# A change to a kernel

A Trainium2 kernel in Tile. Each change is traced through the code before it is run; then its result is given, and at the end why.

## The inputs

From the reference program:

~~~python
D_MODEL = 2048
BATCH = 1
SEQ = 256
DEPTH = 1
N_HEADS_A = 16
HEAD_DIM_A = 128
Q_RANK = 512
KV_RANK = 256
N_HEADS_IDX = 16
HEAD_DIM_IDX = 64
TOP_K_MAX = 256
Q_BLOCK = 128
N_BUCKETS = 32
MAX_DISTANCE = 128
SSM_EXPAND = 2
D_INNER = SSM_EXPAND * D_MODEL
SSM_HEAD_DIM = 64
N_HEADS_B = D_INNER // SSM_HEAD_DIM
SSM_GROUPS = 8
D_STATE = 128
CONV_WIDTH = 4
CHUNK = 128
D_XBC = D_INNER + 2 * SSM_GROUPS * D_STATE
D_FF = ((8 * D_MODEL // 3 + 255) // 256) * 256
IN_SPLITS = (Q_RANK, KV_RANK, HEAD_DIM_IDX, N_HEADS_IDX, D_INNER, D_XBC, N_HEADS_B, D_MODEL, D_MODEL)
D_IN_PROJ = sum(IN_SPLITS)
EPS = 1e-6
kernel_name = "hybrid_dsa_ssd_gated_block"
~~~

The reference program's inputs, by name, type and shape:

~~~text
x: float32 [1, 256, 2048]
c: float32 [1, 2048]
w_ada: float32 [1, 2048, 12288]
b_ada: float32 [1, 12288]
norm1_g: float32 [1, 2048]
w_in: float32 [1, 2048, 15248]
cq_norm_g: float32 [1, 512]
ckv_norm_g: float32 [1, 256]
kidx_norm_g: float32 [1, 64]
kidx_norm_b: float32 [1, 64]
w_uq: float32 [1, 512, 2048]
w_iq: float32 [1, 512, 1024]
w_uk: float32 [1, 256, 2048]
w_uv: float32 [1, 256, 2048]
rel_bias: float32 [32, 16]
conv_w: float32 [1, 4, 6144]
conv_b: float32 [1, 6144]
dt_bias: float32 [1, 64]
a_log: float32 [1, 64]
d_skip: float32 [1, 64]
ssm_norm_g: float32 [1, 4096]
w_proj_a: float32 [1, 2048, 2048]
w_proj_b: float32 [1, 4096, 2048]
w_out: float32 [1, 2048, 2048]
norm2_g: float32 [1, 2048]
w_gate: float32 [1, 2048, 5632]
w_up: float32 [1, 2048, 5632]
w_down: float32 [1, 5632, 2048]
final_g: float32 [2048]
~~~

## The kernel

This version passes the check below. Parts that the changes do not touch are left out, as marked.

~~~python
from collections import deque
from contextlib import ExitStack
import concourse.bass as bass
import concourse.tile as tile
from concourse import mybir
from concourse._compat import with_exitstack
from concourse.masks import make_identity
F32 = mybir.dt.float32
F32R = mybir.dt.float32r
AF = mybir.ActivationFunctionType
ALU = mybir.AluOpType
PSUM = bass.MemoryType.PSUM
DRAM = bass.MemoryType.DRAM
P = 128
NACC = 4
NRES = 8
ZLEAD = 9
NWARM = 14
NCYC = 3
AHEAD = 2
BG = (4, 8, 8, 24, 4)
SSD_LAG = 3
OUTC = ((0, 1), (1, 2), (2, 4), (12, 14), (4, 6), (6, 8), (14, 16), (8, 10), (10, 12))
OUTP = 12
PARTS = (2, 3, 4, 4, 3)
NS = 40
L = 256
D = 2048
KT = D // P
NH = 16
FF = 5632
FT = FF // P
LEAD1 = 2048 // (2048 // (256 * PARTS[0]) * 128)
SEEDED = (1, 2)
EPS = 1e-6
NEG = -1e30
LOW = -2e38
GONE = -3e38
C_C, C_N1, C_BADA, C_CQ, C_CKV, C_CW, C_CB, C_SSM, C_N2, C_FIN = 0, 16, 32, 128, 132, 134, 326, 374, 406, 422
NCOLS = 438
@with_exitstack
def hybrid_block_kernel(
    ctx: ExitStack,
    tc: tile.TileContext,
    x,
    cols,
    rows,
    dskip,
    relb,
    onehot,
    ada1,
    ada2,
    w_s,
    w_z,
    w_iq,
    w_att,
    w_pa,
    w_ssm,
    w_pb,
    w_out,
    w_gu,
    w_dn,
    out,
):
    nc = tc.nc
    act, dve, pool, pe = nc.scalar, nc.vector, nc.gpsimd, nc.tensor
    def open_pool(stack, name, bufs=1, space=None, side=None):
        kw = {} if space is None else {"space": space}
        if side:
            kw["side"] = side
        if name in ("pa1", "pa2", "pb1", "pb2", "pc", "pf", "psa", "pss", "pa"):
            kw["reuse_waits"] = "tile"
        return stack.enter_context(tc.tile_pool(name=name, bufs=bufs, **kw))
    cst = open_pool(ctx, "cst")
    wp = open_pool(ctx, "wp", 3)
    hp = open_pool(ctx, "hp")
    tmp = open_pool(ctx, "tmp", 2)
    stl, str_ = ExitStack(), ExitStack()
    ctx.callback(stl.close)
    ctx.callback(str_.close)
    pcy = open_pool(stl, "pcy", 1, PSUM, "left")
    cyc = [pcy.tile([P, 2, L], F32, name=f"cyc{i}") for i in range(NCYC)]
    pres = open_pool(str_, "pres", 1, PSUM, "right")
    res = [pres.tile([P, 2, L], F32, name=f"res{i}") for i in range(NRES // 2)]
    banks = {"side": open_pool(stl, "pss0", 1, PSUM, "left")}
    def open_side():
        str_.close()
        banks["side"] = open_pool(str_, "pss", 8 - NACC, PSUM, "right")
    def open_acc():
        stl.close()
        banks["acc"] = open_pool(stl, "psa", NACC, PSUM, "left")
# ... lines 92 to 95 left out
    def ps_side(name):
        return banks["side"].tile([P, 512], F32, tag="ps", name=name)
# ... lines 98 to 103 left out
    def load_to(n):
        while state["loaded"] < min(n, len(entries)):
            e = state["loaded"]
            if e < LEAD1:
                raw = part[:, 8 * e + 8 : 8 * e + 16].rearrange("p a b -> p (a b)")
            elif e < state["nx"] and e % 6 == 3:
                raw = px.tile([P, 2048], F32, tag="rawx", name=f"raw{e}")
            elif e < state["nl"] and e % 6 == 4:
                raw = part[:, 0:8].rearrange("p a b -> p (a b)")
            elif e < state["nl"] and e % 6 == 5:
                raw = rawy
            else:
                raw = wp.tile([P, 2048], F32, tag="raw", name=f"raw{e}")
            src = entries[e][0]
            nc.sync.dma_start(raw[:, : src.shape[1]], src)
            raws[e] = raw
            state["loaded"] += 1
    def process_to(n):
        while state["done"] <= n:
            e = state["done"]
            load_to(max(LEAD1 + 4, e + (6 if e + 6 < state["nl"] else 4 if e + 4 < state["nx"] else 3)))
            entries[e][1](raws.pop(e))
            state["done"] += 1
    def advance():
        for _ in range(len(gens)):
            g = gens.popleft()
            try:
                next(g)
                gens.append(g)
            except StopIteration:
                pass
# ... lines 135 to 139 left out
    def drain():
        while gens or serial:
            advance()
    class Job:
        def __init__(self, src, fn, pre=None, ticks=1, tk=False, piece=2048):
            self.piece = piece
            self.fn, self.pre, self.ticks, self.tk = fn, pre, ticks, tk
            self.first = False
            self.entry = len(entries)
            entries.append((src, self.split))
        def split(self, raw):
            self.wh = wp.tile([P, 16, P], F32R, tag="wh", name=f"wh{self.entry}")
            self.wl = wp.tile([P, 16, P], F32R, tag="wl", name=f"wl{self.entry}")
            whf = self.wh.rearrange("p a b -> p (a b)")
            wlf = self.wl.rearrange("p a b -> p (a b)")
            n = self.piece
            for c in range(0, 2048, n):
                o = slice(c, c + n)
                act.activation(whf[:, o], raw[:, o], AF.Copy)
                dve.tensor_tensor(wlf[:, o], raw[:, o], whf[:, o].bitcast(F32), op=ALU.subtract)
    jobs = []
    def flush():
        while deferred:
            deferred.popleft()[1]()
    def run_jobs():
        for i, job in enumerate(jobs):
            flush()
            if job.first and job.pre:
                job.pre()
            process_to(jobs[min(i + AHEAD, len(jobs) - 1)].entry)
            if job.pre and not job.first:
                job.pre()
            state["job"] = i
            job.fn(job.wh, job.wl)
            while deferred and deferred[0][0] < i:
                deferred.popleft()[1]()
            for _ in range(1 if job.tk else job.ticks):
                advance()
    def mm3(acc, wh, wl, rhs, first, last):
        if acc.shape[1] > L:
            pe.matmul(acc, wh, rhs, start=first, stop=last)
            pe.matmul(acc[:, :L], wl, rhs[:, :L], start=False, stop=last, skip_group_check=True)
            return
        pe.matmul(acc, wh, rhs[:, :L], start=first, stop=False)
        pe.matmul(acc, wh, rhs[:, L:], start=False, stop=False)
        pe.matmul(acc, wl, rhs[:, :L], start=False, stop=last)
    accs = {}
    def product_jobs(key, srcs, order, rhs, post, pre=None, ticks=1, pref=None, wide=False, narrow=()):
        count, seen = {}, {}
        for m, _ in order:
            count[m] = count.get(m, 0) + 1
        def body(part):
            def fn(wh, wl):
                for t, (m, k) in enumerate(part):
                    n = seen.get(m, 0)
                    if n == 0:
                        if pref:
                            pref(m)
                        while deferred and len(deferred) + len(accs) >= NACC:
                            deferred.popleft()[1]()
                        accs[key, m] = banks["acc"].tile([P, 512], F32, tag="acc", name=f"acc_{key}_{m}")
                        if not wide or m in narrow:
                            accs[key, m] = accs[key, m][:, :L]
                    acc = accs[key, m]
                    mm3(acc, wh[:, t], wl[:, t], rhs(k), n == 0, n == count[m] - 1)
                    if t < 15 and (t + 1) * ticks // 16 > t * ticks // 16:
                        advance()
                    seen[m] = n + 1
                    if n == count[m] - 1:
                        del accs[key, m]
                        deferred.append((state["job"], lambda m=m, acc=acc: post(m, acc)))
            return fn
        for g, src in enumerate(srcs):
            jobs.append(Job(src, body(order[16 * g : 16 * g + 16]), pre if g == 0 else None, ticks, True))
    def evac(acc, dst):
        lo = tmp.tile([P, L], F32, tag="ev", name="ev", bufs=3)
        act.activation(lo, acc[:, L:], AF.Copy)
        dve.tensor_tensor(dst, acc[:, :L], lo, op=ALU.add)
    def split_act(val, hl):
        act.activation(hl[:, :L], val, AF.Copy)
        dve.tensor_tensor(hl[:, L:], val, hl[:, :L].bitcast(F32), op=ALU.subtract)
    cc = cst.tile([P, NCOLS], F32, name="cc")
    nc.sync.dma_start(cc, cols)
    rw = mxp.tile([P, L], F32, name="rw")
    dsk = mxp.tile([P, 32], F32, name="dsk")
    dskw = mxp.tile([P, 64], F32, name="dskw")
    ident = cst.tile([P, P], F32, name="ident")
    make_identity(nc, ident)
    ones = cst.tile([P, P], F32, name="ones")
    pool.memset(ones, 1.0)
    tri = mxp.tile([P, P], F32, name="tri")
    pool.affine_select(tri, ones, [[1, P]], ALU.is_ge, 0.0, base=0, channel_multiplier=-1)
    rb = cst.tile([32, 16], F32, name="rb")
    eps = cst.tile([P, 1], F32, name="eps")
    pool.memset(eps, EPS)
    cact = cst.tile([P, 16], F32, name="cact")
    a1 = cst.tile([P, 16], F32, name="a1")
    s1 = cst.tile([P, 16], F32, name="s1")
    mods = cst.tile([P, 4, 16], F32, name="mods")
    a2 = cst.tile([P, 16], F32, name="a2")
    dt = mxp.tile([P, 2, 64], F32, name="dt")
    acs = mxp.tile([P, 2, 64], F32, name="acs")
    dend = mxp.tile([P, 64], F32, name="dend")
    ctmp = cst.tile([P, 16], F32, name="ctmp")
    act.activation(ctmp, cc[:, C_C : C_C + 16], AF.Tanh, scale=0.5)
    dve.tensor_scalar(cact, cc[:, C_C : C_C + 16], 0.5, None, op0=ALU.mult)
    dve.scalar_tensor_tensor(cact, ctmp, 1.0, cact, op0=ALU.add, op1=ALU.mult)
    dve.tensor_scalar(cc[:, C_CW : C_CB + 48], cc[:, C_CW : C_CB + 48], 0.5, None, op0=ALU.mult)
    d_z = dr.tile([32, P, L], F32, name="d_z")
    d_sa = dr.tile([16, P, L], F32, name="d_sa")
    d_x1 = dr.tile([16, P, L], F32, name="d_x1")
    d_sga = dr.tile([16, P, L], F32, name="d_sga")
    d_sgb = dr.tile([16, P, L], F32, name="d_sgb")
    d_acs = dr.tile([64, L], F32, name="d_acs")
    d_rb = dr.tile([16, 384], F32, name="d_rb")
    d_tz = dr.tile([16, P, 384], F32, name="d_tz")
    def inv_rms(dst, ps, n):
        act.activation(dst, ps, AF.Sqrt, bias=eps[: dst.shape[0]], scale=1.0 / n)
        dve.reciprocal(dst, dst)
    def rms_cols(sums, n, name):
        ps = ps_side(name)
        for i, s in enumerate(sums):
            for c in range(2):
                pe.matmul(
                    ps[:, c : c + 1], s[:, c * P : c * P + P], ones[:, 0:1],
                    start=(i == 0 and c == 0), stop=(i == len(sums) - 1), skip_group_check=True,
                )
        r = tmp.tile([P, 2], F32, tag="rcol", name="rcol")
        inv_rms(r, ps[:, 0:2], n)
        return r
    def rms_all(r, name):
        ps = ps_side(name + "b")
        for c in range(2):
            pe.matmul(
                ps[:, c * P : c * P + P], r[:, c : c + 1].to_broadcast([P, P]), ident, start=True, stop=True
            )
        return ps[:, :L]
    def rms_rows(sums, n, name):
        return rms_all(rms_cols(sums, n, name), name)
    h = hp.tile([P, KT, 512], F32R, tag="h", name="h")
    A = {}
    sta, sts, st0 = ExitStack(), ExitStack(), ExitStack()
    psc = open_pool(sta, "psc", side="right")
    A["sc"] = psc.tile([P, 384], F32, name="sc")
    stw = ExitStack()
    rawy = open_pool(stw, "py", side="right").tile([P, 2048], F32, name="rawy")
    def open_pa():
        stw.close()
        pa = open_pool(sta, "pa", side="right")
        A["kv"] = pa.tile([P, 2, 512], F32R, name="kvs")
        A["cq"] = pa.tile([P, 4, 512], F32R, name="cqs")
    pS = open_pool(sts, "ps_part")
    part = pS.tile([P, NS, L], F32, name="part")
    stx = ExitStack()
    px = open_pool(stx, "px")
    p0 = open_pool(st0, "p0")
    xs0 = p0.tile([P, KT, L], F32, name="xs0")
    xr = bgp.tile([P, 1024], F32, tag="acc2", name="xr")[:, :L]
    def load_x():
        for q in range(4):
            nc.sync.dma_start(xs0[:, 4 * q : 4 * q + 4], x[4 * q : 4 * q + 4].rearrange("k p t -> p k t"))
    def norm1():
        ps = ps_side("n1")[:, :L]
        for k in range(KT):
            sq = tmp.tile([P, L], F32, tag="zv" if k % 2 else "zt", name="sq")
            act.activation(sq, xs0[:, k], AF.Square)
            pe.matmul(ps, ones, sq, start=(k == 0), stop=(k == KT - 1))
        inv_rms(xr, ps, D)
    def warm():
        ps = cyc[0]
        for _ in range(NWARM):
            pe.matmul(ps.rearrange("p a (b c) -> p (a b) c", b=2), ones, ones[:, None, :].to_broadcast([P, 4, P]), start=True, stop=True)
    def ada1_entries(k0, n):
        w = 256 * n
        per = 2048 // w
        off = 16 * P * 256 * k0
        res = []
        def fn_for(a, b):
            def fn(raw):
                if a == 0:
                    state["acc"] = p0.tile([P, 256 * max(PARTS)], F32, tag="aacc", name=f"aacc{k0}", bufs=2)
                acc = state["acc"][:, :w]
                hw = w // 2 if b == KT else w
                for c in range(0, w, hw):
                    for k in range(a, b):
                        o = w * (k - a) + c
                        r, v = raw[:, o : o + hw], acc[:, c : c + hw]
                        if k == 0:
                            dve.tensor_scalar(v, r, cact[:, 0:1], None, op0=ALU.mult)
                        else:
                            dve.scalar_tensor_tensor(v, r, cact[:, k : k + 1], v, op0=ALU.mult, op1=ALU.add)
                if b == KT:
                    with tc.high_priority(400):
                        finish(acc)
            return fn
        def finish(acc):
            ps = ps_side(f"ada{k0}")
            for b in range(2 * n):
                pe.matmul(ps[:, b : b + 1], acc[:, b * P : b * P + P], ones[:, 0:1], start=True, stop=True)
            sl = slice(k0, k0 + n)
            dve.tensor_tensor(s1[:, sl], ps[:, 0:n], cc[:, C_BADA + k0 : C_BADA + k0 + n], op=ALU.add)
            dve.tensor_tensor(a1[:, sl], ps[:, n : 2 * n], cc[:, C_BADA + 16 + k0 : C_BADA + 16 + k0 + n], op=ALU.add)
            dve.scalar_tensor_tensor(
                a1[:, sl], a1[:, sl], 1.0, cc[:, C_N1 + k0 : C_N1 + k0 + n], op0=ALU.add, op1=ALU.mult
            )
            for k in range(k0, k0 + n):
                x_, a_, s_ = xs0[:, k], a1[:, k : k + 1], s1[:, k : k + 1]
                dve.scalar_tensor_tensor(x_, x_, a_, xr, op0=ALU.mult, op1=ALU.mult)
                act.activation(h[:, k, :L], x_, AF.Identity, bias=s_)
                dve.scalar_tensor_tensor(h[:, k, L:], x_, s_, h[:, k, :L].bitcast(F32), op0=ALU.add, op1=ALU.subtract)
            if k0 + n == KT:
                st0.close()
                open_a1()
        for a in range(0, KT, per):
            b = min(a + per, KT)
            src = ada1[off + P * w * a : off + P * w * b].rearrange("(p f) -> p f", p=P)
            res.append((src, fn_for(a, b)))
        return res
    def ada2_entry(v, half, g):
        def fn(raw):
            if g == 0:
                state["acc2"] = bgp.tile([P, 1024], F32, tag="acc2", name=f"acc2_{v}_{half}")
            a = state["acc2"]
            for j in range(2):
                k = 2 * g + j
                r = raw[:, 1024 * j : 1024 * j + 1024]
                if k == 0:
                    dve.tensor_scalar(a, r, cact[:, 0:1], None, op0=ALU.mult)
                else:
                    dve.scalar_tensor_tensor(a, r, cact[:, k : k + 1], a, op0=ALU.mult, op1=ALU.add)
            if g == 7:
                ps = ps_side(f"ada2_{v}_{half}")
                for b in range(8):
                    pe.matmul(ps[:, b : b + 1], a[:, b * P : b * P + P], ones[:, 0:1], start=True, stop=True)
                o = C_BADA + 16 * (v + 2) + 8 * half
                s = slice(8 * half, 8 * half + 8)
                dve.tensor_tensor(mods[:, v, s], ps[:, 0:8], cc[:, o : o + 8], op=ALU.add)
                if v == 2:
                    o = C_N2 + 8 * half
                    dve.scalar_tensor_tensor(a2[:, s], mods[:, 2, s], 1.0, cc[:, o : o + 8], op0=ALU.add, op1=ALU.mult)
                if v in (0, 3):
                    dve.tensor_scalar(mods[:, v, s], mods[:, v, s], 0.5, None, op0=ALU.mult)
        entries.append((ada2[16 * v + 8 * half + g], fn))
    bg = deque()
    def add_bg(n=1):
        for _ in range(n):
            if bg:
                ada2_entry(*bg.popleft())
    hr = lambda k: h[:, k]
    def full(key, src, post, **kw):
        product_jobs(key, [src], [(0, k) for k in range(KT)], hr, lambda m, acc: post(acc), **kw)
    sta1, sta2 = ExitStack(), ExitStack()
    flatpart = part.rearrange("p a b -> p (a b)")
    slots = {"q": (0, 512), "k": (1024, 512), "v": (8704, 512), "t1": (3072, 512)}
    slots.update({"bm": (4096, 384), "lg": (5632, 384), "pT": (7168, 384)})
    turn = {}
    def att_tile(tag):
        a, n = slots[tag]
        i = turn[tag] = turn.get(tag, -1) + 1
        a += n * (i % (4 if n == 384 else 3 if tag == "v" else 2))
        return flatpart[:, a : a + n]
    def open_a1():
        p1 = A["t"] = open_pool(sta1, "pa1", 2)
        A["kT"] = p1.tile([P, L], F32, name="kT", bufs=1)
        A["wi"] = p1.tile([P, 2, 16], F32, name="wi", bufs=1)
        A["kd"], A["wi0"], A["lat"] = part[:, 0], part[:, 1], part[:, 2:8]
        A["qi"] = part[:, 16:24]
    def open_a2():
        drain()
        sta1.close()
        stx.close()
        A["t"] = open_pool(sta2, "pa2", 2)
        A["o"] = A["t"].tile([P, 16, 512], F32R, name="o", bufs=1)
    def bias_gen():
# ... lines 414 to 418 left out
        yield
        ps = ps_side("rb")
        pe.matmul(ps[:16, :384], rb, oh[:32], start=True, stop=True)
        act.activation(rs[:16], ps[:16, :384], AF.Copy)
# ... lines 423 to 433 left out
    def kd_gen():
        t = A["t"]
        ps = ps_side("kdT")
        for c in range(2):
            pe.transpose(ps[:, c * P : c * P + P], A["kd"][:, c * P : c * P + P], ident)
            pe.transpose(ps[:, (2 + c) * P : (3 + c) * P], A["wi0"][:, c * P : c * P + P], ident)
        tk = t.tile([P, 4, P], F32, tag="tk", name="tk", bufs=1)
# ... lines 441 to 443 left out
        st = t.tile([P, 2, 6], F32, tag="st", name="st", bufs=1)
        mv = t.tile([P, 2, 2], F32, tag="mv", name="mv", bufs=1)
# ... lines 446 to 451 left out
        v = t.tile([P, 2, 64], F32, tag="spv", name="spv", bufs=1)
        e = t.tile([P, 2, 64], F32, tag="spe", name="spe", bufs=1)
        u = t.tile([P, 2, 64], F32, tag="spu", name="spu", bufs=1)
        w = t.tile([P, 2, 64], F32, tag="spw", name="spw", bufs=1)
# ... lines 456 to 458 left out
        dve.scalar_tensor_tensor(e, v, -1.0, v, op0=ALU.mult, op1=ALU.max)
        act.activation(e, e, AF.Exp, scale=-1.0)
        yield
        dve.tensor_scalar(u, e, 2.0, None, op0=ALU.add)
# ... lines 463 to 474 left out
        na = t.tile([P, 64], F32, tag="na", name="na", bufs=1)
        act.activation(na, rw[:, 192:256], AF.Exp)
        yield
        da = t.tile([P, 2, 64], F32, tag="da", name="da", bufs=1)
        dve.tensor_tensor(da, dt, na[:, None, :].to_broadcast([P, 2, 64]), op=ALU.mult)
        dve.tensor_scalar(fl(da), fl(da), -1.0, None, op0=ALU.mult)
        yield
        ps = ps_side("acs")
        pe.matmul(ps[:, 0:128], tri, fl(da), start=True, stop=True)
        pe.matmul(ps[:, 128:256], ones, fl(da), start=True, stop=True)
        ps2 = ps_side("acsT")
        for c in range(2):
            pe.matmul(ps2[:64, c * P : c * P + P], da[:, c], tri, start=True, stop=True)
        dve.tensor_copy(fl(acs), ps[:, 0:128])
        at = t.tile([64, L], F32, tag="at", name="at", bufs=1)
# ... lines 490 to 494 left out
    def norm_gen():
        t = A["t"]
        lat = A["lat"]
        sq = t.tile([P, 6, L], F32, tag="lsq", name="lsq", bufs=1)
        act.activation(sq.rearrange("p a b -> p (a b)"), lat.rearrange("p a b -> p (a b)"), AF.Square)
        yield
        ps = ps_side("latn")
        for k in range(6):
            o = 0 if k < 2 else L
            pe.matmul(ps[:, o : o + L], ones, sq[:, k], start=(k in (0, 2)), stop=(k in (1, 5)))
        yield
        rr = t.tile([P, 2, L], F32, tag="lrr", name="lrr", bufs=1)
        inv_rms(rr[:, 0], ps[:, :L], 256)
        inv_rms(rr[:, 1], ps[:, L:], 512)
        mv = A["mv"]
        ri = t.tile([P, 2, 1], F32, tag="ri", name="ri", bufs=1)
        inv_rms(ri[:, :, 0], mv[:, :, 1], 1.0)
        yield
        for k in range(6):
# ... lines 514 to 521 left out
        kn = t.tile([P, 2, P], F32, tag="kn", name="kn", bufs=1)
# ... lines 523 to 529 left out
        yield
        ps = ps_side("kT")
        for c in range(2):
            pe.transpose(ps[:, c * P : c * P + P], kn[:, c], ident)
        act.activation(A["kT"], ps[:, :L], AF.Copy)
    def index_gen():
        t = A["t"]
        sc, kT, wi = A["sc"], A["kT"], A["wi"]
        for hd in range(NH):
            if hd % 2 == 0:
                rows_ = [slice(64 * i, 64 * i + 64) for i in range(2)]
                pair = [ps_side(f"ix{hd + i}") for i in range(2)]
                for o, r in zip(pair, rows_):
                    pe.matmul(o[:, 0:128], A["qi"][r, hd // 2, 0:128], kT[r, 0:128], start=True, stop=True)
                for o, r in zip(pair, rows_):
                    pe.matmul(o[:, 128:384], A["qi"][r, hd // 2, 128:256], kT[r], start=True, stop=True)
            ps = pair[hd % 2]
            rl = t.tile([P, 384], F32, tag="rl", name="rl")
            act.activation(rl, ps[:, :384], AF.Relu)
            for b, s in ((0, slice(0, 128)), (1, slice(128, 384))):
                if hd == 0:
                    dve.tensor_scalar(sc[:, s], rl[:, s], wi[:, b, 0:1], None, op0=ALU.mult)
                else:
                    dve.scalar_tensor_tensor(
                        sc[:, s], rl[:, s], wi[:, b, hd : hd + 1], sc[:, s], op0=ALU.mult, op1=ALU.add
                    )
            if hd % 2:
                yield
        pool.affine_select(sc[:, 0:128], sc[:, 0:128], [[-1, 128]], ALU.is_ge, LOW, base=0, channel_multiplier=1)
        pool.affine_select(sc[:, 128:384], sc[:, 128:384], [[-1, 256]], ALU.is_ge, LOW, base=128, channel_multiplier=1)
        yield
        for r in range(8):
            for b, s in ((0, slice(0, 128)), (1, slice(128, 384))):
                m8 = t.tile([P, 8], F32, tag=f"m8{b}", name="m8")
                dve.max(m8, sc[:, s])
                dve.match_replace(sc[:, s], m8, sc[:, s], GONE)
            if r % 2:
                yield
        dve.tensor_scalar(sc, sc, -2.5e38, NEG, op0=ALU.is_gt, op1=ALU.mult)
        pool.affine_select(sc[:, 0:128], sc[:, 0:128], [[-1, 128]], ALU.is_ge, NEG, base=0, channel_multiplier=1)
        pool.affine_select(sc[:, 128:384], sc[:, 128:384], [[-1, 256]], ALU.is_ge, NEG, base=128, channel_multiplier=1)
    NP_ = len(PARTS)
    NPAIR = (NS - NRES) // 2
    def pair_of(m):
        return part[:, m : m + 2]
    def cyc_at(i):
        return i // NPAIR, NRES + 2 * (i % NPAIR), cyc[i % NCYC]
    def part_done(r, m):
        v = pair_of(m)
        last = r == NP_ - 1
        if m < NRES:
            if last:
                act.activation(v, res[m // 2], AF.Copy)
                if m == 0:
                    open_pa()
                    gens.append(kd_gen())
                elif m == NRES - 2:
                    gens.append(norm_gen())
                    open_side()
            return
        i = r * NPAIR + (m - NRES) // 2
        bank = cyc_at(i)[2]
        if r == 0 or r in SEEDED:
            act.activation(v, bank, AF.Copy)
        else:
            dve.tensor_tensor(v, bank, v, op=ALU.add)
        if i + NCYC < NP_ * NPAIR:
            r2, m2, _ = cyc_at(i + NCYC)
            if r2 in SEEDED:
                act.activation(bank, pair_of(m2), AF.Copy)
        if last:
            act.activation(v, v, AF.Tanh, scale=0.5)
            if m % 4 == 2:
                d, o = (d_sga, m - 10) if m < 24 else (d_sgb, m - 26)
                nc.sync.dma_start(d[o : o + 4].rearrange("m p t -> p m t"), part[:, m - 2 : m + 2])
    def add_parts():
        flat, k0 = [], 0
        starts, adas = [], []
        for r, n in enumerate(PARTS):
            starts.append(len(flat))
            adas.append(ada1_entries(k0, n))
            flat += [(r, m, k, k - k0, n) for m in range(NS) for k in range(k0, k0 + n)]
            k0 += n
        starts.append(len(flat))
        def body(tiles):
            def fn(wh, wl):
                for t, (r, m, k, c, n) in enumerate(tiles):
                    bank = res[m // 2] if m < NRES else cyc_at(r * NPAIR + (m - NRES) // 2)[2]
                    acc = bank[:, m % 2]
                    first = c == 0 and m % 2 == 0 and (r == 0 if m < NRES else r not in SEEDED)
                    pe.matmul(acc, wh[:, t], h[:, k, :L], start=first, stop=False, skip_group_check=True)
                    pe.matmul(acc, wh[:, t], h[:, k, L:], start=False, stop=False, skip_group_check=True)
                    pe.matmul(acc, wl[:, t], h[:, k, :L], start=False, stop=(c == n - 1), skip_group_check=True)
                    if c == n - 1 and m % 2:
                        part_done(r, m - 1)
            return fn
        entries.extend(adas[0])
        for g in range(len(flat) // 16):
            jobs.append(Job(w_s[g], body(flat[16 * g : 16 * g + 16])))
            for r in range(NP_ - 1):
                a, b = (max(0, (starts[i] - 16) // 16) for i in (r, r + 1))
                if a <= g < b:
                    q = adas[r + 1]
                    entries.extend(q[len(q) * (g - a) // (b - a) : len(q) * (g - a + 1) // (b - a)])
        state["nx"] = len(entries)
        state["nl"] = jobs[starts[NP_ - 1] // 16 - 1].entry
    def add_iq():
        def post(m, acc):
            act.activation(A["qi"][:, m], acc, AF.Copy)
        product_jobs(
            "iq", [w_iq[0], w_iq[1]], [(m, k) for m in range(8) for k in range(4)], lambda k: A["cq"][:, k], post
        )
    def add_z(j, ticks=1):
        def post(acc):
            v = tmp.tile([P, L], F32, tag="zv", name="zs")
            evac(acc, v)
            th = tmp.tile([P, L], F32, tag="zt", name="zt")
            act.activation(th, v, AF.Tanh, scale=0.5)
            dve.scalar_tensor_tensor(th, th, 1.0, v, op0=ALU.add, op1=ALU.mult)
            nc.sync.dma_start(d_z[j], th)
        full(f"z{j}", w_z[j], post, ticks=ticks, wide=True)
    QS = 128.0 ** -0.5
    def head_gen(hd, q, k, v, t1):
        t = A["t"]
        o = A["o"][:, hd]
        i = hd % 2
        ps = ps_side(f"lg{hd}")
        pe.matmul(ps[:, 0:128], q[:, i, 0:128], k[:, i, 0:128], start=True, stop=True)
        pe.matmul(ps[:, 128:384], q[:, i, 128:256], k[:, i], start=True, stop=True)
        bm = att_tile("bm")
        sc = A["sc"]
        pool.tensor_tensor(bm[:, 0:128], t1[:, i, 128:256], sc[:, 0:128], op=ALU.add)
        pool.tensor_tensor(bm[:, 128:384], t1[:, i], sc[:, 128:384], op=ALU.add)
        yield
        lg = att_tile("lg")
        mx = t.tile([P, 4], F32, tag="mx", name="mx")
# ... lines 666 to 674 left out
        yield
        ps = ps_side(f"pT{hd}")
        for b in range(3):
            pe.transpose(ps[:, b * P : b * P + P], lg[:, b * P : b * P + P], ident)
        pT = att_tile("pT")
        act.activation(pT, ps[:, :384], AF.Copy)
        yield
        ps = ps_side(f"av{hd}")
        pe.matmul(ps[:, 0:128], v[:, 0, i * P : i * P + P], pT[:, 0:128], start=True, stop=True)
        pe.matmul(ps[:, 128:256], v[:, 0, i * P : i * P + P], pT[:, 128:256], start=True, stop=False)
# ... lines 685 to 687 left out
    def add_pair(j):
        def fn(wh, wl):
# ... lines 690 to 698 left out
            for i in range(2):
                if i:
                    acc = ps_side("acc_q")[:, :L]
                else:
                    acc = banks["acc"].tile([P, 512], F32, tag="acc", name="acc_q")[:, :L]
                for c in range(4):
                    mm3(acc, wh[:, 4 * i + c], wl[:, 4 * i + c], cq[:, c], c == 0, c == 3)
                act.activation(q[:, i], acc, AF.Copy, scale=QS)
            for i in range(2):
                if i:
                    acc = ps_side("acc_k")[:, :L]
                else:
                    acc = banks["acc"].tile([P, 512], F32, tag="acc", name="acc_k")[:, :L]
# ... lines 712 to 714 left out
            acc = banks["acc"].tile([P, 512], F32, tag="acc", name="acc_v")
# ... lines 716 to 728 left out
            for i in range(2):
                gens.append(head_gen(2 * j + i, q, k, v, t1))
        jobs.append(Job(w_att[j], fn, ticks=0))
    def add_pa(m, pre=None):
        def post(_, acc):
            sa = tmp.tile([P, L], F32, tag="zt", name="sa")
            evac(acc, sa)
            dve.scalar_tensor_tensor(sa, A.pop(("sga", m)), 1.0, sa, op0=ALU.add, op1=ALU.mult)
            nc.sync.dma_start(d_sa[m], sa)
        def pref(_):
            sg = A["sga", m] = tmp.tile([P, L], F32, tag="zv", name="sgar")
            nc.sync.dma_start(sg, d_sga[m])
        product_jobs(f"pa{m}", [w_pa[m]], [(m, k) for k in range(KT)], lambda k: A["o"][:, k], post, pre=pre, pref=pref, wide=True)
    stb = ExitStack()
    stb2 = ExitStack()
    B = {}
    def open_b():
# ... lines 746 to 751 left out
        B["pb"] = B["p"].tile([P, 16, L], F32, name="pbacc")
# ... lines 753 to 755 left out
        B["u"] = [t.tile([P, 3 + L], F32, name=f"u{i}") for i in range(2)]
        for u in B["u"]:
            pool.memset(u[:, 0:3], 0.0)
    def conv_post(g, i):
        j = 4 * g + i if i < 4 else (32 + g if i == 4 else 40 + g)
        def post(acc):
            t = B["t"]
            u = B["u"][i % 2]
            if i == 0:
                while len(serial) > 1:
                    advance()
                B["xc"] = t.tile([P, 4, L], F32, tag="xc", name="xc", bufs=2)
                B["bc"] = t.tile([P, 2, L], F32, tag="bc", name="bc", bufs=1)
                B["ar"] = t.tile([P, 8, L], F32, tag="ar", name="ar", bufs=1)
                nc.sync.dma_start(B["ar"], d_acs[8 * g : 8 * g + 8].partition_broadcast(P))
            evac(acc, u[:, 3:])
            c = t.tile([P, L], F32, tag="cv", name="cv", bufs=2)
            th = t.tile([P, L], F32, tag="ct", name="ct", bufs=1)
            w = lambda k: cc[:, C_CW + 48 * k + j : C_CW + 48 * k + j + 1]
            act.activation(c, u[:, 3:], AF.Identity, scale=w(3), bias=cc[:, C_CB + j : C_CB + j + 1])
            for k in range(3):
                dve.scalar_tensor_tensor(c, u[:, k : k + L], w(k), c, op0=ALU.mult, op1=ALU.add)
# ... lines 778 to 780 left out
            if i == 5:
                serial.append(ssd_gen(g, B["xc"], B["bc"], B["ar"]))
        return post
    def ssd_gen(g, xc, bc, ar):
        for _ in range(SSD_LAG):
            yield
        t = B["t"]
        hs = slice(8 * g, 8 * g + 8)
        px = [ps_side("px0"), ps_side("px1")]
        for c in range(2):
            for j in range(4):
                pe.transpose(px[c][:, j * P : j * P + P], xc[:, j, c * P : c * P + P], ident)
        pcb = ps_side("pcb")
        for c in range(2):
            s = slice(c * P, c * P + P)
            pe.matmul(pcb[:, s], bc[:, 0, s], bc[:, 1, s], start=True, stop=True)
        pe.transpose(pcb[:, 256:384], bc[:, 0, 0:P], ident)
        cbm = t.tile([P, 2, P], F32, tag="cbm", name="cbm", bufs=1)
        bt = t.tile([P, P], F32, tag="bt", name="bt", bufs=1)
        xd = t.tile([P, 2, 512], F32, tag="xd", name="xd", bufs=1)
        cd = t.tile([P, 8, P], F32, tag="cd", name="cd", bufs=1)
# ... lines 802 to 804 left out
        for i in range(8):
            for c in range(2):
                a = acs[:, c, 8 * g + i : 8 * g + i + 1]
                s = dd[:, i, c * P : c * P + P]
                act.activation(s, s, AF.Relu, bias=a, scale=-1.0)
        ddf = dd.rearrange("p a b -> p (a b)")
        act.activation(ddf, ddf, AF.Exp, scale=-1.0)
        yield
        for c in range(2):
# ... lines 814 to 821 left out
        xe = t.tile([P, 512], F32, tag="xe", name="xe", bufs=1)
# ... lines 823 to 833 left out
        yield
        pst = ps_side("pst")
        pe.matmul(pst, bt, xe, start=True, stop=True)
        st = t.tile([P, 512], F32, tag="xe", name="sta", bufs=1)
        act.activation(st, pst, AF.Copy)
        yield
        sqa = t.tile([P, L], F32, tag="ysqa", name="ysqa", bufs=1)
        def load_z(j):
            z = t.tile([P, L], F32, tag="zr", name="zr", bufs=2)
            nc.sync.dma_start(z, d_z[4 * g + j])
            return z
        def finish(j, py, z):
            y = xc[:, j]
            dve.scalar_tensor_tensor(y, y, dsk[:, 4 * g + j : 4 * g + j + 1], py[:, :L], op0=ALU.mult, op1=ALU.add)
            pool.tensor_tensor(y, y, z, op=ALU.mult)
            sq = sqa if j == 0 else tmp.tile([P, L], F32, tag="zt", name="ysq")
            act.activation(sq, y, AF.Square, scale=0.5)
            if j:
                pool.tensor_tensor(sqa, sqa, sq, op=ALU.add)
        prev = None
        for j in range(4):
            z = load_z(j)
            py = ps_side("py")
            pair = [(py[64 * i : 64 * i + 64], 2 * j + i, slice(128 * j + 64 * i, 128 * j + 64 * i + 64)) for i in range(2)]
            for o, hd, xs in pair:
# ... lines 859 to 874 left out
        y = B["y"][g] = B["p"].tile([P, 4, 512], F32R, tag="y", name="y", bufs=4)
# ... lines 876 to 884 left out
    ssm_half = mxp.tile([P, 32], F32, name="ssm_half")
    dve.tensor_scalar(ssm_half, cc[:, C_SSM : C_SSM + 32], 0.5, None, op0=ALU.mult)
    def add_conv(g, i, pre=None):
        full(f"cv{g}_{i}", w_ssm[6 * g + i], conv_post(g, i), pre=pre, ticks=3, wide=True)
    def add_pb(q, mp, pre=None, ticks=1):
        def post(m, acc):
            pb = B["pb"][:, m]
            if q == 0:
                act.activation(pb, acc, AF.Copy)
                return
            if q < 3:
                dve.tensor_tensor(pb, acc, pb, op=ALU.add)
                if q == 2:
                    merge_most(m, pb)
            else:
                merge(m, pb, acc)
        def rhs(k):
            g = 2 * q + k // 4
            while g not in B["done"]:
                advance()
            return B["y"][g][:, k % 4]
# ... lines 906 to 908 left out
    def open_c():
        drain()
        stb2.close()
        Cc["p"] = open_pool(stb, "pc")
        Cc["mg"] = Cc["p"].tile([P, 16, 512], F32R, name="mg")
        Cc["sgb"] = {}
    def merge_load(m):
        sg = tmp.tile([P, L], F32, tag="zv", name="sgr")
        nc.sync.dma_start(sg, d_sgb[m])
        Cc["ld", m] = sg
    def merge_most(m, pb):
        sa = tmp.tile([P, L], F32, tag="zt", name="sar")
        nc.sync.dma_start(sa, d_sa[m])
        dve.scalar_tensor_tensor(pb, Cc.pop(("ld", m)), 1.0, pb, op0=ALU.add, op1=ALU.mult)
        pool.tensor_tensor(pb, pb, sa, op=ALU.add)
    def merge(m, pb, acc):
        sg = Cc.pop(("ld", m))
        dve.scalar_tensor_tensor(sg, sg, 1.0, acc, op0=ALU.add, op1=ALU.mult)
        dve.tensor_tensor(pb, pb, sg, op=ALU.add)
        split_act(pb, Cc["mg"][:, m])
        Cc["done"] = m
    def sum_squares(pool_, val, first, last, key):
        sq = tmp.tile([P, L], F32, tag="zv", name="sqs")
        act.activation(sq, val, AF.Square)
        if not last:
            act.activation(ctmp[:, 0:1], sq[:, 0:1], AF.Sqrt)
        if last:
            key["last"] = sq
        elif first:
            key["acc"] = pool_.tile([P, L], F32, tag="ssq", name="ssq") if pool_ else key["x2"][:, 16]
            pool.tensor_copy(key["acc"], sq)
        else:
            pool.tensor_tensor(key["acc"], key["acc"], sq, op=ALU.add)
    def add_out(m):
        def rhs(k):
            if k > Cc["done"]:
                flush()
            return Cc["mg"][:, k]
        def pref(_):
            if m == 0:
                Cc["x1"] = B["pb"]
            nc.sync.dma_start(Cc["x1"][:, m], x[m])
        def post(_, acc):
            x1 = Cc["x1"][:, m]
            if acc.shape[1] > L:
                dve.scalar_tensor_tensor(x1, acc[:, L:], mods[:, 0, m : m + 1], x1, op0=ALU.mult, op1=ALU.add)
            dve.scalar_tensor_tensor(x1, acc[:, :L], mods[:, 0, m : m + 1], x1, op0=ALU.mult, op1=ALU.add)
            nc.sync.dma_start(d_x1[m], x1)
            sum_squares(Cc["p"], x1, m == 0, m == 15, Cc)
        product_jobs(f"out{m}", [w_out[m]], [(m, k) for k in range(KT)], rhs, post, pref=pref, wide=True, narrow=(15,))
    Fd = {}
    stf = ExitStack()
    def norm2():
        flush()
        drain()
        dummy = ps_side("busy")
        for _ in range(4):
            pe.matmul(dummy[:, :L], ones, Cc["acc"], start=True, stop=True)
        r = rms_cols([Cc["acc"], Cc["last"]], D, "n2")
        rp, r = r, rms_all(r, "n2")
        for _ in range(4):
            pe.matmul(dummy[:, :L], rp[:, 0:1].to_broadcast([P, P]), Cc["last"], start=True, stop=True)
        h2 = Fd["h2"] = hp.tile([P, KT, 512], F32R, tag="h", name="h2")
        for k in range(KT):
            val = Cc["x1"][:, k]
            dve.scalar_tensor_tensor(val, val, a2[:, k : k + 1], r, op0=ALU.mult, op1=ALU.mult)
# ... lines 975 to 981 left out
        Fd["act"] = Fd["p"].tile([P, FT, 512], F32R, name="ffact")
    NK = 3
    def gu_post(m, acc):
        i = m // 2
        if m % 2 == 0:
            g = Fd["g"] = tmp.tile([P, L], F32, tag="zv", name="gv")
            th = tmp.tile([P, L], F32, tag="ev", name="th", bufs=3)
            evac(acc, g)
            act.activation(th, g, AF.Tanh, scale=0.5)
            dve.scalar_tensor_tensor(g, th, 1.0, g, op0=ALU.add, op1=ALU.mult)
            return
        g = Fd["g"]
        u = tmp.tile([P, L], F32, tag="zt", name="uv")
# ... lines 995 to 997 left out
    def add_gu_first():
        order = [(m, k) for k in range(KT) for m in range(2 * NK)]
        def body(tiles):
            def fn(wh, wl):
                for t, (m, k) in enumerate(tiles):
                    if k == 0:
                        kw = dict(tag="acc") if m < NACC else dict(tag="ps")
                        accs["g", m] = banks["acc" if m < NACC else "side"].tile([P, 512], F32, name=f"acc_g{m}", **kw)
                    mm3(accs["g", m], wh[:, t], wl[:, t], Fd["h2"][:, k], k == 0, k == KT - 1)
                    if k == KT - 1:
                        acc = accs.pop(("g", m))
                        deferred.append((state["job"], lambda m=m, acc=acc: gu_post(m, acc)))
            return fn
        for g in range(2 * NK):
            jobs.append(Job(w_gu[g], body(order[16 * g : 16 * g + 16]), norm2 if g == 0 else None, piece=512 if g == 2 else 2048))
            jobs[-1].first = g == 0
    def add_gu(i):
        product_jobs(
            f"gu{i}", [w_gu[2 * i], w_gu[2 * i + 1]], [(2 * i + m, k) for m in range(2) for k in range(KT)],
            lambda k: Fd["h2"][:, k], gu_post, wide=True,
        )
    def add_down():
        def pref(m):
            if m == 0:
                Fd["x2"] = hp.tile([P, 32, L], F32, tag="h", name="x2")
            nc.sync.dma_start(Fd["x2"][:, m], d_x1[m])
        def post(m, acc):
            x2 = Fd["x2"][:, m]
            if acc.shape[1] > L:
                dve.scalar_tensor_tensor(x2, acc[:, L:], mods[:, 3, m : m + 1], x2, op0=ALU.mult, op1=ALU.add)
            dve.scalar_tensor_tensor(x2, acc[:, :L], mods[:, 3, m : m + 1], x2, op0=ALU.mult, op1=ALU.add)
            sum_squares(None, x2, m == 0, m == 15, Fd)
            act.activation(x2, x2, AF.Copy, scale=cc[:, C_FIN + m : C_FIN + m + 1])
        product_jobs(
            "dn", [w_dn[g] for g in range(44)], [(m, k) for m in range(16) for k in range(FT)],
# ... lines 1033 to 1039 left out
    class Spread:
        def __init__(self, jobs_, n):
            self.jobs, self.n, self.i = jobs_, n, 0
        def __call__(self):
            a, b = self.n * self.i // self.jobs, self.n * (self.i + 1) // self.jobs
            add_bg(b - a)
            self.i += 1
    sp = Spread(ZLEAD, BG[0])
    for i in range(ZLEAD):
        add_z(next(zs))
        sp()
    first_pair = len(jobs)
    sp = Spread(28 - ZLEAD, BG[1])
    for j in range(8):
# ... lines 1054 to 1057 left out
    for _ in range(12 - ZLEAD):
# ... lines 1059 to 1067 left out
    for g in range(8):
        for i in range(6):
            add_conv(g, i, pre=open_b if g == 0 and i == 0 else None)
            sp()
            if i % 2:
                if g < 4 and nz < 32:
                    add_z(next(zs))
                    nz += 1
                elif g >= 4:
                    add_pb(*next(pbs))
        if g >= 4:
            add_pb(*next(pbs))
    sp = Spread(16, BG[4])
    for q, mp in pbs:
        add_pb(q, mp, pre=open_c if (q, mp) == (3, 0) else None, ticks=2 if q == 2 else 1)
        sp()
    for m in range(16):
        add_out(m)
        if m < 15:
            n = len(bg)
            add_bg(-(-n // (15 - m)))
    bg.extend(bg_last)
    add_gu_first()
    for i in range(NK, FT):
        add_gu(i)
        if i >= 8:
            add_bg()
    add_down()
    def hook(job, fn):
        old = job.pre
        def pre():
            if old:
                old()
            fn()
        job.pre = pre
    hook(jobs[28], lambda: gens.append(bias_gen()))
    hook(jobs[NS], lambda: (flush(), drain(), open_acc()))
    hook(jobs[NS + 2], lambda: (flush(), gens.append(index_gen())))
    hook(jobs[first_pair], open_a2)
    warm()
    load_to(LEAD1 - 1)
    load_x()
    load_to(LEAD1)
    norm1()
    run_jobs()
    flush()
    drain()
    rp = rms_rows([Fd["acc"], Fd["last"]], D, "nf")
    r = Fd["x2"][:, 17]
    act.activation(r, rp, AF.Copy)
    for i, (a, b) in enumerate(OUTC):
        eng, f = (pool, r) if a >= OUTP else (dve, rp)
        v = Fd["x2"][:, a:b]
        eng.tensor_tensor(v, v, f[:, None, :].to_broadcast([P, b - a, L]), op=ALU.mult)
        (nc.scalar if i % 2 else nc.sync).dma_start(out[a:b].rearrange("m p t -> p m t"), v)
    stf.close()
def _pack(inputs):
    import math
    import numpy as np
    f = lambda n: np.asarray(inputs[n])
    one = lambda n: f(n)[0]
    def tiles(w):
        k, m = w.shape
        return w.reshape(k // P, P, m // P, P).transpose(2, 1, 0, 3).reshape(m // P, P, -1)
    col = lambda v: v.reshape(-1, P).T
    w_in = one("w_in")
    o, parts = 0, {}
    for n, s in (("cq", 512), ("ckv", 256), ("k", 64), ("w", 16), ("z", 4096), ("xbc", 6144), ("dt", 64), ("ga", 2048), ("gb", 2048)):
        parts[n] = w_in[:, o : o + s]
        o += s
    arr = {}
    arr["x"] = f("x")[0].T.reshape(KT, P, L)
    arr["cols"] = np.concatenate(
        [
            col(v)
            for v in (
                f("c")[0], one("norm1_g"), one("b_ada"), one("cq_norm_g"), one("ckv_norm_g"),
                one("conv_w").reshape(-1), one("conv_b"), one("ssm_norm_g"), one("norm2_g"), f("final_g"),
# ... lines 1146 to 1159 left out
    ada = one("w_ada")
    pieces, k0 = [], 0
    for n in PARTS:
        a = ada[:, :4096].reshape(KT, P, 2, KT, P)[:, :, :, k0 : k0 + n].reshape(KT, P, 256 * n)
        per = 2048 // (256 * n)
        for b in range(0, KT, per):
            pieces.append(a[b : b + per].transpose(1, 0, 2).reshape(-1))
        k0 += n
    arr["ada1"] = np.concatenate(pieces)
    arr["ada2"] = ada[:, 4096:].reshape(8, 2, P, 4, 2, 1024).transpose(3, 4, 0, 2, 1, 5).reshape(64, P, 2048)
# ... lines 1170 to 1172 left out
    )
    blocks = first.reshape(KT, P, NS, P).transpose(0, 2, 1, 3)
    flat, k0 = [], 0
    for n in PARTS:
        flat.append(blocks[k0 : k0 + n].transpose(1, 0, 2, 3).reshape(-1, P, P))
        k0 += n
    arr["w_s"] = np.concatenate(flat).reshape(NS, 16, P, P).transpose(0, 2, 1, 3).reshape(NS, P, 2048)
    arr["w_z"] = tiles(parts["z"])
    arr["w_iq"] = one("w_iq").reshape(4, P, 2, 4, P).transpose(2, 1, 3, 0, 4).reshape(2, P, 2048)
# ... lines 1182 to 1192 left out
    gu = np.stack([g, u], axis=1).reshape(2 * FT, P, 2048)
    lead = gu[:6].reshape(6, P, KT, P).transpose(2, 0, 1, 3).reshape(6, 16, P, P).transpose(0, 2, 1, 3).reshape(6, P, 2048)
    arr["w_gu"] = np.concatenate([lead, gu[6:]])
    arr["w_dn"] = (
# ... lines 1197 to 1199 left out
_INS = [
    "x", "cols", "rows", "dskip", "relb", "onehot", "ada1", "ada2", "w_s", "w_z", "w_iq", "w_att",
    "w_pa", "w_ssm", "w_pb", "w_out", "w_gu", "w_dn",
]
def kernel(**inputs):
# ... lines 1205 to 1210 left out
    for name in _INS:
        a = packed[name]
        arrays[f"in_{name}_dram"] = a
        args.append(nc.dram_tensor(f"in_{name}_dram", a.shape, mybir.dt.from_np(a.dtype), kind="ExternalInput").ap())
    args.append(nc.dram_tensor("out_0_dram", (16, P, L), F32, kind="ExternalOutput").ap())
# ... lines 1216 to 1221 left out
~~~

## The check

Each version is built for the chip and then run in the instruction-level simulator with its race detector on. The run must end, and the outputs must be finite and agree with the reference within bounds. A version can fail by a data race, a semaphore race, a deadlock, NaN or inf, wrong values, a read of memory that it has not written, or a refusal by the build. The simulator fills memory that was never written with NaN and refuses most reads of bytes that still belong to an earlier tile. Tile gives a tile its slot at its first write; tiles of one tag take their slots in the order in which the code first writes them, while other ready work may be reordered; a deadlock over slots is found when the kernel is built.

## Change 1, to the kernel above

~~~diff
--- before.py
+++ after.py
@@ -15,14 +15,16 @@
 NACC = 4
 NRES = 8
 ZLEAD = 9
-NWARM = 14
+NWARM = 13
+NWARM2 = 5
+NSQ = 12
 NCYC = 3
 AHEAD = 2
 BG = (4, 8, 8, 24, 4)
 SSD_LAG = 3
 OUTC = ((0, 1), (1, 2), (2, 4), (12, 14), (4, 6), (6, 8), (14, 16), (8, 10), (10, 12))
 OUTP = 12
-PARTS = (2, 3, 4, 4, 3)
+PARTS = (2, 2, 3, 4, 5)
 NS = 40
 L = 256
 D = 2048
@@ -31,7 +33,7 @@
 FF = 5632
 FT = FF // P
 LEAD1 = 2048 // (2048 // (256 * PARTS[0]) * 128)
-SEEDED = (1, 2)
+SEEDED = (1, 2, 3)
 EPS = 1e-6
 NEG = -1e30
 LOW = -2e38
@@ -245,6 +247,7 @@
     dve.tensor_scalar(cact, cc[:, C_C : C_C + 16], 0.5, None, op0=ALU.mult)
     dve.scalar_tensor_tensor(cact, ctmp, 1.0, cact, op0=ALU.add, op1=ALU.mult)
     dve.tensor_scalar(cc[:, C_CW : C_CB + 48], cc[:, C_CW : C_CB + 48], 0.5, None, op0=ALU.mult)
+    act.activation(ctmp[:, 0:1], eps, AF.Sqrt)
     d_z = dr.tile([32, P, L], F32, name="d_z")
     d_sa = dr.tile([16, P, L], F32, name="d_sa")
     d_x1 = dr.tile([16, P, L], F32, name="d_x1")
@@ -298,13 +301,18 @@
     def load_x():
         for q in range(4):
             nc.sync.dma_start(xs0[:, 4 * q : 4 * q + 4], x[4 * q : 4 * q + 4].rearrange("k p t -> p k t"))
+    n1 = {}
+    def squares(k0, k1, ones):
+        if k0 == 0:
+            n1["ps"] = cyc[1][:, 0]
+        for k in range(k0, k1):
+            sq = n1["sq"] = tmp.tile([P, L], F32, tag="zv" if k % 2 else "zt", name="sq")
+            act.activation(sq, xs0[:, k], AF.Square)
+            pe.matmul(n1["ps"], ones, sq, start=(k == 0), stop=(k == KT - 1))
     def norm1():
-        ps = ps_side("n1")[:, :L]
-        for k in range(KT):
-            sq = tmp.tile([P, L], F32, tag="zv" if k % 2 else "zt", name="sq")
-            act.activation(sq, xs0[:, k], AF.Square)
-            pe.matmul(ps, ones, sq, start=(k == 0), stop=(k == KT - 1))
-        inv_rms(xr, ps, D)
+        inv_rms(xr, n1["ps"], D)
+        for _ in range(NWARM2):
+            pe.matmul(cyc[0][:, 0], ones, n1["sq"], start=True, stop=True)
     def warm():
         ps = cyc[0]
         for _ in range(NWARM):
@@ -319,7 +327,7 @@
                 if a == 0:
                     state["acc"] = p0.tile([P, 256 * max(PARTS)], F32, tag="aacc", name=f"aacc{k0}", bufs=2)
                 acc = state["acc"][:, :w]
-                hw = w // 2 if b == KT else w
+                hw = w // 2 if b == KT and k0 else w
                 for c in range(0, w, hw):
                     for k in range(a, b):
                         o = w * (k - a) + c
@@ -331,6 +339,11 @@
                 if b == KT:
                     with tc.high_priority(400):
                         finish(acc)
+                        if k0 == 0:
+                            dve.memset(acc[:, :P], 1.0)
+                            squares(NSQ, KT, acc[:, :P])
+                            norm1()
+                        scale()
             return fn
         def finish(acc):
             ps = ps_side(f"ada{k0}")
@@ -342,6 +355,7 @@
             dve.scalar_tensor_tensor(
                 a1[:, sl], a1[:, sl], 1.0, cc[:, C_N1 + k0 : C_N1 + k0 + n], op0=ALU.add, op1=ALU.mult
             )
+        def scale():
             for k in range(k0, k0 + n):
                 x_, a_, s_ = xs0[:, k], a1[:, k : k + 1], s1[:, k : k + 1]
                 dve.scalar_tensor_tensor(x_, x_, a_, xr, op0=ALU.mult, op1=ALU.mult)
@@ -625,7 +639,7 @@
             return fn
         entries.extend(adas[0])
         for g in range(len(flat) // 16):
-            jobs.append(Job(w_s[g], body(flat[16 * g : 16 * g + 16])))
+            jobs.append(Job(w_s[g], body(flat[16 * g : 16 * g + 16]), piece=512 if g == 0 else 2048))
             for r in range(NP_ - 1):
                 a, b = (max(0, (starts[i] - 16) // 16) for i in (r, r + 1))
                 if a <= g < b:
@@ -1105,10 +1119,9 @@
     hook(jobs[NS + 2], lambda: (flush(), gens.append(index_gen())))
     hook(jobs[first_pair], open_a2)
     warm()
-    load_to(LEAD1 - 1)
+    load_to(LEAD1)
     load_x()
-    load_to(LEAD1)
-    norm1()
+    squares(0, NSQ, ones)
     run_jobs()
     flush()
     drain()
~~~

### Trace

1. The diff, in order.
- Constants: NWARM 13, new NWARM2 and NSQ, PARTS (2, 2, 3, 4, 5), SEEDED (1, 2, 3). They touch `flat`, `starts`, the ada1 entries, `aacc`, `LEAD1`, `nl`, `nx` and the host packing.
- A one-column Sqrt into `ctmp`.
- `squares` and `norm1`: the sum of squares moves from the side bank to `cyc[1][:, 0]`, with filler matmuls into `cyc[0][:, 0]`.
- `hw`: part 0 is no longer halved.
- After `finish`: memset of `acc[:, :P]`, the last four squares, `norm1`, then `scale`.
- Job 0 is split in pieces of 512.
- Start-up: `load_to(LEAD1)`, `load_x`, `squares(0, 12, ones)`.

2. Shapes of the new PARTS. The sum is 16. `LEAD1` = 2048 // (4·128) = 4. Entries per part: w = 512, per 4, 4 entries; again 4; w = 768, per 2, 8; w = 1024, per 2, 8; w = 1280, per 1, 16. The printed packing of `ada1` uses the same `per`, and the `off` arithmetic follows `k0`. With n = 5, `raw[:, 0:640]` and `raw[:, 640:1280]` lie inside the 1280 loaded columns. `ps[:, 0:10]` fits one bank. `w_s` is packed from PARTS in the order of `flat`.

3. Is `h[:, k]` written before its jobs? `starts` = 0, 80, 160, 280, 440, 640. The windows over g are 0–4, 4–9, 9–16 and 16–26. Part 1 is first used in job 5, and its last entry follows job 3. Part 2: job 10, entries to job 8. Part 3: job 17, entries to job 15. Part 4: job 27, entries to job 25. `process_to` runs two jobs ahead, so each `scale` precedes its matmuls in code. Closed by the entry order.

4. Raw staging. Entries before job 26: 4 + 26 + 36 = 66, so `nl` = 66; `nx` = 80. Staging in `part[:, 0:8]` and `rawy` is confined to `e < nl`, all processed by job 24. `part_done(4, 0)` comes at tile 449, in job 28, and only there are `part[:, 0:2]` written and `rawy` closed by `open_pa`. At e = 59 loading reaches 64; e = 62 brings 65 into `rawy`, and e = 63 brings 66 into a `wp` slot. The lead entries 0–3 still occupy part[8:40], before any `part_done`.

5. Seeding part 3. Is the previous sum in place and are the written-bits set? `part_done(2, m)` copies the bank to `v`; three pairs before (3, m) the bank gets `pair_of(m2)` on ACT. Here i + 3 against NPAIR = 16: the value was stored 13 pairs earlier. Bits: r = 0 sends `start=True` on the even half, and the odd half overwrites and sets its own. Parts 1, 2 and 3 send no start, so the PSUM page of the Trainium skill has them add to engine-written data. Part 4 starts afresh, and its `dve.tensor_tensor(v, bank, v, op=ALU.add)` adds the running sum. Trips i = 0 (r 0), i = 48 (r 3, seeded at i = 45) and i = 79 (r 4, added, no further seed) agree.

6. Sum of squares in `cyc[1]`. k = 0 starts, k = 11 leaves the group open, k = 12..15 continue it, and k = 15 stops it. Does another matmul start in that bank between? `warm` and the fillers write `cyc[0]`; `finish` writes the side bank; jobs reach `cyc[1]` at m = 10, tile 20, which is job 1. So no other `start` clears those bits. `high_priority` cannot put k = 12 ahead of k = 11: both write the same columns, a tracked dependency.

7. `acc[:, :P]` as ones. `finish` reads it on PE for b = 0; the memset is a later write to the same tile, so it is ordered behind those reads. The four matmuls read 1.0 on [128, 128] fp32, legal beside an fp32 `sq`. The parameter `ones` shadows only within `squares`; `norm1` uses the outer tile. The next part takes a fresh `aacc`.

8. First reads. Is `xr` written before `scale`? `norm1()` precedes `scale()` at k0 = 0, and later parts come after. `n1["sq"]` is the k = 15 tile, read by the fillers before any later "zv" allocation. The "zt"/"zv" writes recycle after the matmul of k − 4, which depends on nothing later. `xs0[:, 0:4]` is scaled only after xr, hence after all squares. The Sqrt reads `eps`, set by `pool.memset`; `ctmp` was already consumed for `cact`.

9. Fillers clear the bits of all of `cyc[0]`. Could that fall amid job 1's groups? They need only `sq`, while job matmuls need `h`, which needs `xr`; they also precede in code and carry raised priority. The first write of m = 8 overlaps their columns and starts anew. Harmless.

10. Generators. `bias_gen` is hooked before job 28's body; `kd_gen` now joins inside that body, so `bias_gen` runs its first segment first. Formerly it was four jobs ahead. The printed lines show no load of `rw`; if one lies in left-out lines of `bias_gen`, its place there is not visible. `norm_gen` joins at tile 479, job 29, one job after `kd_gen` as formerly (jobs 32 and 33), so the `A["mv"]` order is retained. `open_a1` comes with the last ada1 entry, processed at job 24, ahead of `kd_gen`.

11. Space. `aacc` grows by 2 × 1024 = 2048 bytes. Visible while `p0` is open: wp 73728, h 32768, part 40960, px 8192, xs0 16384, aacc 10240, psc 1536, rawy 8192, tmp 7232, cst about 3456, mxp about 3328; together 206016. One 4096-byte slot of `bgp` makes 210112, under the ≈208 KiB that the Trainium skill's SBUF page leaves. The buffer count of `bgp` is on a left-out line; a second slot would make 214208. That is an open point on space, and the printed default is `bufs=1`.

12. Remaining items. `hw` = w for part 0 gives one chunk of 512. Job 0's split covers 0, 512, 1024 and 1536. `load_to(LEAD1)` loads the same four tiles, only ahead of x.

13. Weighing. No printed line shows a fault. The riskiest new access is the group left open in `cyc[1]` and finished with the memset `acc`; it is closed by `squares(NSQ, KT, acc[:, :P])` continuing with `start=False` in a bank no other matmul starts between k = 0 and k = 15. Residual doubt lies in the hidden pool size and hidden `bias_gen` lines. The forecast is that the version will pass.

Verdict before the run: it passes the check (chance of passing: 82 in 100).

### Result

The version passed the check.

## Why change 1 passed

A near version deadlocked:

~~~text
DeadlockException: Deadlock detected!
Tile ada0_236 (needed by I-237, InstMatmult from kernel.py::351) is waiting for a slot of tag 'ps' of pool 'pss0' (bufs=1); all of that tag's slots are held by n1_174.
Tile wh10_361 (needed by I-363, InstActivation from kernel.py::160) is waiting for a slot of tag 'wh' of pool 'wp' (bufs=3); all of that tag's slots are held by wh4_272, wh6_289, wh8_301.
Tile aacc4_499 (needed by I-500, InstTensorScalarPtr from kernel.py::336) is waiting for a slot of tag 'aacc' of pool 'p0' (bufs=2); all of that tag's slots are held by aacc0_217, aacc2_283.
[cut]
~~~

From that version to this one:

~~~diff
--- before.py
+++ after.py
@@ -305,5 +305,5 @@
     def squares(k0, k1, ones):
         if k0 == 0:
-            n1["ps"] = ps_side("n1")[:, :L]
+            n1["ps"] = cyc[1][:, 0]
         for k in range(k0, k1):
             sq = n1["sq"] = tmp.tile([P, L], F32, tag="zv" if k % 2 else "zt", name="sq")
~~~

The place that could most easily have broken is the sum of squares, now held open across `finish(acc)`. `squares(0, NSQ, ones)` runs k = 0 to 11 at start-up. The last four run only after `finish`, using `acc[:, :P]` refilled by `dve.memset(acc[:, :P], 1.0)`, which must follow the reads of `acc` by the `finish` matmuls. The accumulator is last read in `norm1`, later still.

`finish` takes its own bank with `ps_side(f"ada{k0}")`, at that stage from `pss0`, which has one slot. The line that keeps this right is `n1["ps"] = cyc[1][:, 0]`: a tile of `pcy`, outside `pss0` and held until `open_acc`, next needed by part 0 at m = 10.

The near version differs only there, with `ps_side("n1")[:, :L]`. Its message names the wait and its holder: `ada0_236` waits for tag 'ps' of 'pss0' (bufs=1), held by `n1_174`. `n1_174` can be released only after the last squares and `inv_rms`, which come after the matmuls that need `ada0_236`. The waits on `wh10_361` and `aacc4_499` likely follow from that.

Before the change, `norm1()` read its bank for the last time ahead of `run_jobs()`, so the single slot was free. The deciding rule, one tile per slot until its last use is done, fits the code and the message.

On a chip. No chip run of this version is shown, and a pass in the simulator leaves that open.

The trace in hindsight. The forecast was right. Step 6 comes nearest: it sees that the group stays open in `cyc[1]`, that "`finish` writes the side bank", and that no other `start` falls between. Steps 7 and 8 add the order of memset, squares and `xr`. Nothing in it asks whether the one-slot `pss0` could hold both `n1` and `ada0`, the risk the near version met, so the real danger is closed only in passing. Step 11 rested on the unprinted buffer count of `bgp`, and step 10 on left-out lines of `bias_gen`; the pass settles both for the build and the simulator.

To carry over. When a change splits an accumulation so that its end waits on another stage, check whether both stages take tiles from the same one-slot pool, and whether the held tile can be released before the other is needed.
